# A change to a kernel

A Trainium2 kernel in raw Bass. Each change is traced through the code before it is run; then its result is given, and at the end why.

## The inputs

From the reference program:

~~~python
D_MODEL = 1024
BATCH = 1
SEQ = 256
DEPTH = 2
N_A = DEPTH // 2
N_B = DEPTH - N_A
FOX_HEADS = 16
FOX_HEAD_DIM = D_MODEL // FOX_HEADS
DIFF_HEADS = 8
DIFF_HEAD_DIM = D_MODEL // (2 * DIFF_HEADS)
DIFF_V_DIM = 2 * DIFF_HEAD_DIM
N_EXPERTS = 16
N_GROUPS = 4
EXPERTS_PER_GROUP = N_EXPERTS // N_GROUPS
TOP_K = 2
D_EXPERT = 512
Q_BLOCK = 128
DEEPNORM_ALPHA = (2 * DEPTH) ** 0.25
DEEPNORM_BETA = (8 * DEPTH) ** -0.25
LN_EPS = 1e-5
NEG_INF = -1e30
kernel_name = "yoco_fox_diffattn_grouped_moe_deepnorm_adaln"
_drawn_inputs = setup_inputs
def setup_inputs(seed: int = 0) -> dict:
    key = jax.random.key(seed)
    keys = jax.random.split(key, 32)
    f32 = jnp.float32
    D = D_MODEL
    kd = DIFF_HEADS * DIFF_HEAD_DIM
    def normal(i, shape, scale):
        return scale * jax.random.normal(keys[i], shape, f32)
    x = normal(0, (BATCH, SEQ, D), 1.0)
    c = normal(1, (BATCH, D), 1.0)
    ada_w = normal(2, (DEPTH, D, 6 * D), 0.5 * D ** -0.5)
    ada_b = normal(3, (DEPTH, 6 * D), 0.02)
    ln_attn_g = 1.0 + normal(4, (DEPTH, D), 0.02)
    ln_attn_b = normal(5, (DEPTH, D), 0.02)
    ln_ffn_g = 1.0 + normal(6, (DEPTH, D), 0.02)
    ln_ffn_b = normal(7, (DEPTH, D), 0.02)
    fox_w_in = jnp.concatenate([
        normal(8, (N_A, D, 2 * D), D ** -0.5),
        normal(9, (N_A, D, D), DEEPNORM_BETA * D ** -0.5),
        normal(10, (N_A, D, FOX_HEADS), D ** -0.5),
    ], axis=-1)
    fox_b_f = 3.0 + normal(11, (N_A, FOX_HEADS), 1.0)
    fox_w_o = normal(12, (N_A, D, D), DEEPNORM_BETA * D ** -0.5)
    kv_ada_w = normal(13, (D, 2 * D), 0.5 * D ** -0.5)
    kv_ada_b = normal(14, (2 * D,), 0.02)
    kv_w = jnp.concatenate([
        normal(15, (D, 2 * kd), D ** -0.5),
        normal(16, (D, DIFF_HEADS * DIFF_V_DIM), DEEPNORM_BETA * D ** -0.5),
    ], axis=-1)
    diff_w_q = normal(17, (N_B, D, 2 * kd), D ** -0.5)
    diff_lambda = normal(18, (N_B, 4, DIFF_HEAD_DIM), 0.1)
    diff_norm_g = 1.0 + normal(19, (N_B, DIFF_V_DIM), 0.02)
    diff_w_o = normal(20, (N_B, DIFF_HEADS * DIFF_V_DIM, D), DEEPNORM_BETA * D ** -0.5)
    router_w = normal(21, (D, N_EXPERTS), D ** -0.5)
    router_b = normal(22, (N_EXPERTS,), 0.01)
    moe_w_gate = normal(23, (DEPTH, N_EXPERTS, D, D_EXPERT), D ** -0.5)
    moe_w_up = normal(24, (DEPTH, N_EXPERTS, D, D_EXPERT), D ** -0.5)
    moe_w_down = normal(25, (DEPTH, N_EXPERTS, D_EXPERT, D), DEEPNORM_BETA * D_EXPERT ** -0.5)
    return {"x": x, "c": c, "ada_w": ada_w, "ada_b": ada_b,
            "ln_attn_g": ln_attn_g, "ln_attn_b": ln_attn_b, "ln_ffn_g": ln_ffn_g, "ln_ffn_b": ln_ffn_b,
            "fox_w_in": fox_w_in, "fox_b_f": fox_b_f, "fox_w_o": fox_w_o,
            "kv_ada_w": kv_ada_w, "kv_ada_b": kv_ada_b, "kv_w": kv_w,
            "diff_w_q": diff_w_q, "diff_lambda": diff_lambda, "diff_norm_g": diff_norm_g, "diff_w_o": diff_w_o,
            "router_w": router_w, "router_b": router_b,
            "moe_w_gate": moe_w_gate, "moe_w_up": moe_w_up, "moe_w_down": moe_w_down}
def setup_inputs(seed=0):
    import zlib
    import numpy as np
    out = dict(_drawn_inputs(seed))
    spreads = {}
    factors = {'kv_ada_b': 3.612, 'diff_norm_g': 8.0}
    for name, (base, spread) in spreads.items():
        noise = np.random.default_rng([zlib.crc32(name.encode()), seed]).standard_normal(out[name].shape)
        drawn = base * np.exp(spread * noise) if base else spread * noise
        out[name] = __import__('jax').numpy.asarray(drawn.astype(out[name].dtype))
    for name, factor in factors.items():
        out[name] = (out[name] * factor).astype(out[name].dtype)
    return out
~~~

## The kernel

This version passes the check below. Parts that the changes do not touch are left out, as marked.

~~~python
import math
from contextlib import ExitStack
import concourse.bass as bass
from concourse import mybir
ALU = mybir.AluOpType
ACT = mybir.ActivationFunctionType
AX = mybir.AxisListType
F32 = mybir.dt.float32
I32 = mybir.dt.int32
P = 128
RING = 6
CAP = 64
BIG = 1e30
FAR = 1e33
def build(nc, x, x_t, cols_in, ada_w, ada_b, ln_attn_g, ln_attn_b, ln_ffn_g, ln_ffn_b, fox_w_in, fox_w_f, fox_w_o,
          kv_ada_w, kv_w, diff_w_q, diff_lambda, diff_w_o,
          router_w, router_b, moe_w_gate, moe_w_up, moe_w_down, out):
    DEPTH = ada_b.shape[0]
    _, S, D = x.shape
    NE = router_b.shape[0]
    FE = 512
    HF = 16
    HD = 8
    KC = D // P
    NB = S // P
    NG, EG = 4, 4
    PAIRS = NE // 2
    ALPHA = (2 * DEPTH) ** 0.25
# ... lines 29 to 33 left out
    assert (DEPTH, D, S, NE, FE, HF, HD) == (2, 1024, 256, 16, 512, 16, 8)
    ada_dram = [ada_w[0], kv_ada_w, ada_w[1]]
    N_ADA = {gi: [] for gi in range(7)}
    N_K, N_V, N_Q, N_WO, N_MOE = [[], []], [[], []], [[], []], [[], []], []
    pieces = []
    def ada(gi, *quarters):
        which, group = ((0, 0), (0, 1), (0, 2), (1, 0), (2, 0), (2, 1), (2, 2))[gi]
        for b in quarters:
            col = 2048 * group + 512 * b
            N_ADA[gi].append(len(pieces))
# ... lines 44 to 48 left out
    def experts_pieces():
        N_MOE.append(len(pieces))
        pieces.extend([None] * (3 * NE))
    ada(0, 2, 0, 3, 1)
    cols(N_K[0], fox_w_in, 1024, 0, 1)
    ada(1, 0, 1)
    cols(N_V[0], fox_w_in, 2048, 0)
    ada(1, 2, 3)
    cols(N_V[0], fox_w_in, 2048, 1)
    ada(2, 0, 1)
    cols(N_Q[0], fox_w_in, 0, 0)
    ada(2, 2, 3)
# ... lines 61 to 68 stand in the diff
    ada(5, 2, 3)
    cols(N_V[1], kv_w, 1024, 1)
    ada(6, 0, 1)
    cols(N_Q[1], diff_w_q, 0, 0)
    ada(6, 2, 3)
    cols(N_Q[1], diff_w_q, 0, 1)
    cols(N_WO[1], diff_w_o, 0, 0, 1)
    experts_pieces()
    SPARES = 2
# ... lines 78 to 87 stand in the diff
        TURN.append(turns[s])
        turns[s] += 1
        free.append(s)
    COLS_C, COLS_ADA, COLS_LN, COLS_NORMG, COLS_BF = 0, KC, KC + 7 * 2 * KC, KC + 7 * 2 * KC + 8 * KC, KC + 7 * 2 * KC + 8 * KC + 1
    NCOLS = COLS_BF + 1
    SC = [(0, 1), (2, 0), (3, 1), (4, 1), (6, 0)]
    SH = [(0, 0), (1, 1), (3, 0), (4, 0), (5, 1)]
    M_NORM = (None, 0, 1, 1, 2)
    GATE = [(1, 0), (2, 1), (5, 0), (6, 1)]
    MROW = {1: 0, 2: 1, 3: 0, 4: 2, 5: 0, 6: 1}
    PAIRS_H = HF // 2
    FROWS = 64 + PAIRS_H
    HT_N = (4, 12, 20, 28, 36)
    ARENA = 9690
    with ExitStack() as ctx:
# ... lines 103 to 106 left out
        ring = sb("ring", [P, RING, 4096])
# ... lines 108 to 112 left out
        mrow = sb("mrow", [P, 3, 512])
        gbc = sb("gbc", [P, 2, D])
        spare = sb("spare", [P, 8, 512])
# ... lines 116 to 125 left out
        before = sb("before", [P, P])
# ... lines 127 to 154 left out
        ps = ctx.enter_context(nc.psum_tensor("ps", [P, 8, 512], F32))
# ... lines 156 to 208 left out
        full = [sem(f"full{i}") for i in range(RING + SPARES)]
        used = [sem(f"used{i}") for i in range(RING + SPARES)]
# ... lines 211 to 218 left out
        lw_in = sem("lw_in")
# ... lines 220 to 223 left out
        mc_r = sem("mc_r")
# ... lines 225 to 229 left out
        mod_mm = sem("mod_mm")
        mod_row = sem("mod_row")
# ... lines 232 to 252 left out
        q_ev = sem("q_ev")
# ... lines 254 to 263 left out
        x_ready = sem("x_ready")
# ... lines 265 to 293 left out
        def slot(n):
            return SLOT[n]
        def room(n):
            if SLOT[n] < RING:
                return ring[:, SLOT[n], :]
            if SLOT[n] == RING:
# ... lines 300 to 303 left out
        def landed(eng, n):
            eng.wait_ge(full[SLOT[n]], 16 * (TURN[n] + 1))
        def spent(eng, n):
            eng.wait_ge(used[SLOT[n]], TURN[n] + 1)
# ... lines 308 to 318 left out
        def ada_cols(gi, v=None):
            lo = COLS_ADA + 2 * KC * gi
            return colb[:, lo:lo + 2 * KC] if v is None else colb[:, lo + KC * v:lo + KC * (v + 1)]
        def ln_cols(norm, which):
            lo = COLS_LN + KC * (2 * norm + which)
            return colb[:, lo:lo + KC]
        def wcols(n):
            return room(n).rearrange("p (k n) -> p k n", k=KC)
        def wdown(n):
            return room(n).rearrange("p (k n) -> p k n", k=4)
        def sel(rowno):
# ... lines 330 to 336 stand in the diff
            w = wcols(n)
            for k in ks:
                if k == 0:
                    ins = alu.tensor_scalar(dst, w[:, 0, :], csig[:, 0:1], None, ALU.mult)
                else:
                    ins = alu.scalar_tensor_tensor(out=dst, in0=w[:, k, :], scalar=csig[:, k:k + 1], in1=dst,
                                                   op0=ALU.mult, op1=ALU.add)
                if k < KC - 1:
                    chain(ins)
                else:
                    ins.then_inc(used[slot(n)], 1)
        SMALL = 4
        UNITS0 = 8 + 1 + 4
        GATE_UNIT = 8
        pj_done = {}
        def number_units():
            count = [0]
            def unit(u, last_of):
                if last_of is None:
                    count[0] += 1
                    pj_done[u] = ("pj_mm", count[0])
                else:
                    pj_done[u] = ("piece", last_of)
            for l in range(2):
                for u in range(8):
                    unit(UNITS0 * l + u, N_K[l][u // 4] if u % 4 == 3 else None)
                if l == 0:
                    unit(GATE_UNIT, None)
                for u in range(4):
                    unit((GATE_UNIT + 1, UNITS0 + 8)[l] + u, N_V[l][u // 2] if u % 2 else None)
        number_units()
        def unit_filled(eng, u):
# ... lines 369 to 371 left out
            else:
                spent(eng, val)
        def q_filled(eng, l, c):
            if c % 4 == 3:
                spent(eng, N_Q[l][c // 4])
# ... lines 377 to 382 left out
        def proj_units(l):
            first = (GATE_UNIT + 1, UNITS0 + 8)[l]
            us = [(UNITS0 * l + u, "k", kT[:, u, :]) for u in range(8)]
            if l == 0:
                us += [(GATE_UNIT, "f", None)]
            us += [(first + u, "v", v[:, u % 2, 512 * (u // 2):512 * (u // 2) + 512]) for u in range(4)]
# ... lines 389 to 391 left out
        def _(sp):
            def load(n):
                if TURN[n]:
                    sp.wait_ge(used[SLOT[n]], TURN[n])
                sp.dma_start(room(n), pieces[n]).then_inc(full[slot(n)], 16)
            def expert_loads(l):
                for i in range(PAIRS):
                    for j in range(6):
                        n = N_MOE[l] + 6 * i + j
                        e = 2 * i + (j // 2 if j < 4 else j - 4)
                        w = (moe_w_gate, moe_w_up, moe_w_down)[j % 2 if j < 4 else 2]
                        if TURN[n]:
                            sp.wait_ge(used[SLOT[n]], TURN[n])
                        if 6 * i + j == RING:
                            sp.wait_ge(x_ready, NB * (2 * l + 1))
                        if 6 * i + j == RING + 1:
                            sp.wait_ge(res_mm, l + 1)
                        sp.dma_start(room(n), w[l, e]).then_inc(full[SLOT[n]], 16)
            def gate_bias(norm):
                lo = 2 * D + 3 * D * (norm % 2)
                sp.dma_start(gbc[:, norm % 2, :], ada_b[norm // 2, lo:lo + D].partition_broadcast(P)
                             ).then_inc(gb_in[norm % 2], 16)
            def norm_rows(norm):
                if norm % 2:
                    sp.wait_ge(used[RING], (norm // 2 + 1) * turns[RING] // DEPTH)
                for i, w in enumerate(((ln_attn_g, ln_attn_b), (ln_ffn_g, ln_ffn_b))[norm % 2]):
                    sp.dma_start(lnw[:, i, :], w[norm // 2, :].partition_broadcast(P)).then_inc(lw_in, 16)
            sp.dma_start(colb[:, :], cols_in[:, :]).then_inc(c_in, 16)
            for n in range(N_MOE[0]):
                if n == 2:
                    sp.dma_start(hcols, x_t[:, :, :]).then_inc(x_in, 16)
                if n == N_V[0][1]:
                    for b in range(NB):
                        sp.dma_start(xres[:, b, :], x[0, b * P:(b + 1) * P, :]).then_inc(xr_in, 16)
                    gate_bias(0)
                    gate_bias(1)
                if n == N_WO[0][0]:
                    norm_rows(0)
                if 2 <= n < RING:
                    landed(sp, n - 2)
                load(n)
# ... lines 433 to 441 stand in the diff
                    sp.wait_ge(x_ready, 2 * NB)
                    norm_rows(2)
                load(n)
            expert_loads(1)
            sp.wait_ge(x_ready, 3 * NB)
            norm_rows(3)
            for b in range(NB):
                sp.wait_ge(x_ready, 3 * NB + b + 1)
                sp.dma_start(out[0, b * P:(b + 1) * P, :], h[:, b, :]).then_inc(stored, 16)
            sp.wait_ge(stored, 16 * NB)
        @block.gpsimd
        def _(pool):
# ... lines 454 to 469 left out
            for t, base in enumerate((0, P, 0)):
# ... lines 471 to 486 left out
            def gained(norm):
                pool.wait_ge(lw_in, 32 * (norm + 1))
                pool.wait_ge(xn_r, 4 * (norm + 1))
                for b in (1, 0):
                    link(g.tensor_tensor(xres[:, b, :], h[:, b, :], lnw[:, 0, :], ALU.mult))
                    g.tensor_tensor(xres[:, b, :], xres[:, b, :], lnw[:, 1, :], ALU.add).then_inc(x_ready, 1)
# ... lines 493 to 495 left out
            def windows(l):
# ... lines 497 to 508 left out
                def window(i, j, o):
                    if i:
                        spent(pool, N_MOE[l] + 6 * (i - 1) + 2 * j + 1)
# ... lines 512 to 541 left out
        def _(act):
# ... lines 543 to 549 left out
            act.dma_start(lamin[:, :, :], diff_lambda[0].partition_broadcast(P)).then_inc(small_in, 16)
            def modulated(out, in_, m, k):
                g_, b_ = modulation(m, k)
                return a.activation(out, in_, ACT.Identity, scale=g_, bias=b_)
            def first_turned(half):
                act.wait_ge(x_in, 16)
                act.wait_ge(cols_r, half + 1)
                for k in range(4 * half, 4 * half + 4, 2):
                    modulated(hT[:, k, :], hcols[:, k, :], 0, k).then_inc(ht_ready[0], 1)
            for half in range(2):
# ... lines 560 to 569 stand in the diff
            def turned_again(m):
                act.wait_ge(cols_r, m + 2)
                act.wait_ge(x_ready, NB * (M_NORM[m] + 1))
                for b in range(NB):
                    for k in range(4):
                        modulated(hcols[:, k, b * P:(b + 1) * P], turned_bank(b, k), m, k).then_inc(ht_ready[0], 1)
            def unit_out(u, dst, kind):
                if u % 2:
                    return
                unit_filled(act, u)
                src_ = ps[:, u % 4, 0:S] if kind == "k" else ps[:, u % 4, :]
                a.activation(dst, src_, ACT.Copy).then_inc(pj_ev[0], 1)
            def queries_out(l, c):
                q_filled(act, l, c)
                a.activation(qT[:, c, :], ps[:, 7, 0:S], ACT.Copy, scale=QSCALE * (1.0, -(2.0 ** (c + 1)))[l]).then_inc(q_ev, 1)
            def forget_gate():
                unit_filled(act, GATE_UNIT)
                a.activation(fT, ps[:, 0, 0:S], ACT.Copy).then_inc(f_in, 1)
# ... lines 588 to 598 left out
            def probs_out(T):
                act.wait_ge(pt_mm, T + 1)
                if T >= HF + 4:
                    act.wait_ge(pv_mm, PAIRS_H + T - HF - 3)
                elif T < HF and T >= 4:
                    act.wait_ge(pv_mm, T // 2 - 1)
                bank = 4 + T % 2 if T < HF else 4
                a.activation(pT[:, T % 4, :], ps[:, bank, 0:3 * P], ACT.Copy).then_inc(pt_ev[0], 1)
            def squares(hd):
                act.wait_ge(pv_mm, PAIRS_H + hd + 1)
# ... lines 609 to 613 left out
            def heads_turned(q, bank):
                act.wait_ge(ot_mm, q + 1)
                a.activation(hT[:, 2 * q:2 * q + 2, :].rearrange("p a b -> p (a b)"), ps[:, bank, :],
                             ACT.Copy, scale=normg).then_inc(ot_ev[0], 1)
# ... lines 618 to 620 left out
            def experts(l):
                def overflow(i, j):
                    n = act.value_load(tabn[0:1, bass.ds(i * 2 + j, 1)], min_val=0, max_val=ROUNDS)
                    b = act.value_load(tabb[0:1, bass.ds(i * 2 + j, 1)], min_val=0, max_val=2 * NE * ROUNDS)
                    with act.If(n > 0):
                        with act.Fori(b, b + n) as g:
                            act.wait_ge(o_pe, g * 5 + 1)
                            a.activation(ogu, ps[:, 6, :], ACT.Copy).then_inc(o_act, 1)
# ... lines 629 to 635 left out
                for i in range(PAIRS):
                    n0 = N_MOE[l] + 6 * i
                    q = i + 8 * l
                    overflow(i, 0)
                    spent(act, n0 + 1)
                    a.activation(gu[:, 0, :], ps[:, 4, :], ACT.Copy).then_inc(gu_ev[0], 1)
# ... lines 642 to 645 left out
                    spent(act, n0 + 3)
                    a.activation(gu[:, 1, :], ps[:, 5, :], ACT.Copy).then_inc(gu_ev[1], 1)
# ... lines 648 to 654 left out
                    unit_out(u, dst, kind)
            queries_out(0, 0)
            for p in range(PAIRS_H + 2):
                if p + 1 < PAIRS_H:
                    queries_out(0, p + 1)
                if p >= 2:
                    probs_out(2 * (p - 2))
                if p < PAIRS_H:
                    exps(2 * p)
# ... lines 664 to 672 stand in the diff
            for (u, kind, dst) in us[:8]:
                unit_out(u, dst, kind)
            turned_again(3)
            for (u, kind, dst) in us[8:]:
                unit_out(u, dst, kind)
            act.wait_ge(lam_r, 1)
            a.activation(lam2[:, 2:4], lam2[:, 0:2], ACT.Exp).then_inc(lam_r, 1)
            act.wait_ge(normg_r, 1)
            queries_out(1, 0)
# ... lines 682 to 703 left out
        def _(dve):
# ... lines 705 to 722 left out
            for half in range(2):
                link(d.tensor_reduce(fsum[:, 64 * half:64 * half + PAIRS_H],
                                     by_head[:, PAIRS_H * half:PAIRS_H * (half + 1), :], AX.X, ALU.add))
            d.tensor_reduce(ssum[:, :], ident[:, :].rearrange("p (s e) -> p e s", s=4)[:, 0:NE, :],
                            AX.X, ALU.add).then_inc(strips_r, 1)
            d.tensor_scalar(identa[:, :], ident[:, :], ALPHA, None, ALU.mult).then_inc(strips_r, 1)
            def modulated(out, in_, m, k):
                g_, b_ = modulation(m, k)
                return d.tensor_scalar(out, in_, g_, b_, ALU.mult, ALU.add)
            def share(gi, j, ks=range(KC)):
                if j == 0 and gi in (2, 6):
# ... lines 734 to 744 stand in the diff
                turned_ = ps[:, bank, :].rearrange("p (k j r) -> p j k r", k=4, j=4)[:, :, :, 0]
                cols_ = ada_cols(gi).rearrange("p (j k) -> p j k", j=4)
                d.tensor_tensor(cols_, cols_, turned_, ALU.add).then_inc(mc_r, 1)
                dve.wait_ge(mc_r, gi)
            def gate_row(norm, bank):
                dve.wait_ge(gate_mm, norm + 1)
                dve.wait_ge(gb_in[norm % 2], 16 * (norm // 2 + 1))
                d.scalar_tensor_tensor(out=gbc[:, norm % 2, :],
                                       in0=ps[:, bank:bank + 2, :].rearrange("p a b -> p (a b)"), scalar=1.0,
                                       in1=gbc[:, norm % 2, :], op0=ALU.add, op1=ALU.add).then_inc(gr_r, 1)
                dve.wait_ge(gr_r, norm + 1)
            def fold_cols(m):
                g_, b_ = modc[:, m, 0, :], modc[:, m, 1, :]
                link(d.tensor_tensor(g_, ln_cols(M_NORM[m], 0), ada_cols(*SC[m]), ALU.mult))
                link(d.tensor_tensor(b_, ln_cols(M_NORM[m], 1), ada_cols(*SC[m]), ALU.mult))
                d.tensor_tensor(b_, b_, ada_cols(*SH[m]), ALU.add).then_inc(cols_r, 1)
                dve.wait_ge(cols_r, m + 2)
            def first_cols(half):
                lo = 4 * half
                for which, (gi, v_) in enumerate((SC[0], SH[0])):
# ... lines 765 to 783 left out
            def turned_again(m):
                dve.wait_ge(x_ready, NB * (M_NORM[m] + 1))
# ... lines 786 to 801 left out
            def soft(H, bias, factor):
                t = H % 4
                dve.wait_ge(s_mm, H + 1)
                for q, (lo, hi) in enumerate(((0, P), (P, 3 * P))):
# ... lines 806 to 837 left out
            def diff_norm(hd):
# ... lines 839 to 843 left out
                for q, (lo, hi) in enumerate(((0, P), (P, 3 * P))):
# ... lines 845 to 868 left out
            def last_normed(norm, b):
# ... lines 870 to 873 left out
                d.scalar_tensor_tensor(out=h[:, b, :], in0=h[:, b, :], scalar=st[:, 8 + b:9 + b], in1=lnw[:, 1, :],
                                       op0=ALU.mult, op1=ALU.add).then_inc(x_ready, 1)
            def y_ready(norm, b, s_):
# ... lines 877 to 879 left out
                elif b == 0:
                    dve.wait_ge(y_mm, l + 1)
                else:
                    spent(dve, N_WO[l][s_])
            def post_norm(norm):
                if norm:
                    dve.wait_ge(x_ready, NB * norm)
# ... lines 887 to 915 left out
            def route(l):
# ... lines 917 to 954 left out
                link(d.tensor_tensor(t3(10), ahead, offs[:, 0:NE].unsqueeze(1).broadcast_to([P, NB, NE]), ALU.add))
                link(d.scalar_tensor_tensor(out=rt[:, 10, :], in0=rt[:, 10, :], scalar=1.0, in1=rt[:, 6, :],
                                            op0=ALU.add, op1=ALU.mult))
                link(d.tensor_reduce(ends[:, 0, :], t3(10), AX.X, ALU.max))
                link(d.tensor_reduce(ends[:, 1, :], t3(10), AX.X, ALU.add))
                link(d.tensor_tensor(ends[:, 2, :], ends[:, 1, :], ends[:, 0, :], ALU.subtract))
                dve.wait_ge(slots_r, l + 1)
                for b in range(NB):
                    link(d.tensor_scalar(pick[:, b, :], slots, ends[:, 2, b:b + 1], None, ALU.is_equal))
# ... lines 964 to 970 stand in the diff
                link(d.tensor_copy(tabo[:, :], offs[0:1, 0:NE]))
                tot = tot48[0:1, 2 * NE:3 * NE]
                link(d.tensor_scalar(cnt[:, 0, :], tot, float(CAP) + 0.5, None, ALU.is_gt))
                for r in range(2, ROUNDS + 1):
                    link(d.tensor_scalar(cnt[:, 1, :], tot, r * float(CAP) + 0.5, None, ALU.is_gt))
                    link(d.tensor_tensor(cnt[:, 0, :], cnt[:, 0, :], cnt[:, 1, :], ALU.add))
                link(d.memset(cnt[:, 2, :], 1.0))
                start = 0.0 if l == 0 else cnt[:, 5, 0:1]
                link(d.tensor_tensor_scan(cnt[:, 3, :], cnt[:, 2, :], cnt[:, 0, :], start, ALU.mult, ALU.add))
# ... lines 980 to 984 left out
            def experts(l):
# ... lines 986 to 998 left out
                def gated(out, lo, bank, done):
                    for q, part_ in enumerate((slice(0, CAP), slice(CAP, P))):
# ... lines 1001 to 1031 left out
                for i in range(PAIRS):
                    n0 = N_MOE[l] + 6 * i
# ... lines 1034 to 1042 left out
                    spent(dve, n0 + 4)
                    gated(y, 0, 4, y_ev[0])
                    spent(dve, n0 + 5)
                    gated(y, CAP, 5, y_ev[1])
            for half in range(2):
                spent(dve, N_ADA[0][2 * half + 1])
# ... lines 1049 to 1055 left out
                ins = d.tensor_reduce(lam2[:, t:t + 1], lamt[:, :], AX.X, ALU.add)
                if t == 0:
                    link(ins)
                else:
                    ins.then_inc(lam_r, 1)
            for (u, kind, dst) in proj_units(0):
                if u != GATE_UNIT:
                    unit_out(u, dst, kind)
                if u == GATE_UNIT + 1:
                    mod_rows(1)
# ... lines 1066 to 1080 stand in the diff
                if p < PAIRS_H:
                    for t in (2 * p, 2 * p + 1):
                        if t >= 4:
                            dve.wait_ge(pt_mm, t - 3)
                        soft(t, maskf, -1.0)
                if 1 <= p <= PAIRS_H:
                    fox_norm(2 * p - 2)
                    fox_norm(2 * p - 1)
                if p < 2:
                    share(2, 3, range(4 * p, 4 * p + 4))
                if p >= 3:
                    pair_out(p - 3)
                if p in (5, 6):
# ... lines 1094 to 1114 stand in the diff
                if (u - UNITS0) in (1, 3, 5):
                    share(5, (u - UNITS0) // 2)
            turned_again(3)
            share(5, 3)
            for (u, kind, dst) in us[8:10]:
                unit_out(u, dst, kind)
            mod_rows(5)
            share(6, 0)
            share(6, 1)
            for (u, kind, dst) in us[10:]:
                unit_out(u, dst, kind)
            mod_cols(5, 4)
            gate_row(2, 5)
            share(6, 2)
# ... lines 1129 to 1132 left out
            for p in range(HD):
                slope = (2.0 ** (-8.0 * (p + 1) / HD))
                if p == 3:
                    mod_rows(6)
# ... lines 1137 to 1144 left out
                if p < 3:
                    share(6, 3, ((0, 1, 2), (3, 4, 5), (6, 7))[p])
                elif p < HD - 1:
# ... lines 1148 to 1157 left out
            mod_cols(6, 7)
            gate_row(3, 5)
            fold_cols(4)
            post_norm(2)
            turned(4)
            route(1)
            experts(1)
            post_norm(3)
        @block.tensor
        def _(pe):
# ... lines 1168 to 1175 stand in the diff
                    for j, n in enumerate(ns):
                        mm = t.matmul(ps[32 * j:32 * j + 32, mod_bank(gi), :], crep[:, k, :], wcols(n)[:, k, :],
                                      start=(k == 0), stop=(k == KC - 1))
                        if k == KC - 1:
                            mm.then_inc(used[slot(n)], 1)
# ... lines 1181 to 1189 stand in the diff
                    pe.wait_ge(q_ev, PAIRS_H + 5)
                for j in quarters:
                    mm = t.matmul(ps[32 * j:32 * j + 32, mod_bank(gi), :], ones[:, 0:32], acc[:, j, :],
                                  start=True, stop=True)
                mm.then_inc(mod_mm, 1)
            def idle_work(n, bank):
                for _ in range(n):
                    t.matmul(ps[:, bank, 0:3 * P], ones[:, :], maskf[:, :], start=True, stop=True)
            def first_modulation():
                pe.wait_ge(consts, 9)
                idle_work(3, 0)
                pe.wait_ge(strips_r, 3)
                pe.wait_ge(csil, 2)
                for at, n in enumerate(N_ADA[0]):
# ... lines 1204 to 1208 left out
                    mm.then_inc(used[slot(n)], 1)
# ... lines 1210 to 1214 left out
                    if at < 3:
                        idle_work((4, 6, 3)[at], at + 1)
            def turn_mod(gi, bank):
                pe.wait_ge(mod_row, gi)
                for kk in range(4):
                    mm = t.transpose(ps[:, bank, kk * P:(kk + 1) * P], mrow[:, MROW[gi], kk * P:(kk + 1) * P], ident[:, :])
                mm.then_inc(mt_mm, 1)
            def spread_gate(norm, bank):
                gi, v_ = GATE[norm]
                pe.wait_ge(mod_row, gi)
                for q in range(2):
                    mm = t.matmul(ps[:, bank + q, :], sel(32 * (2 * v_ + q)), mrow[:, MROW[gi], :], start=True, stop=True)
# ... lines 1227 to 1240 stand in the diff
            def stream_turned(m):
# ... lines 1242 to 1247 stand in the diff
                    else:
                        pe.wait_ge(pj_ev[u % 2], pj_even(u - 3) if u % 2 == 0 else pj_odd(u - 3))
            def turned_units(u, ns, src):
                for piece in ns:
                    landed(pe, piece)
                    for cc in range(4):
                        unit_free(u)
                        for k in range(KC):
                            mm = t.matmul(ps[:, u % 4, 0:S], wcols(piece)[:, k, cc * P:(cc + 1) * P], src[:, k, :],
                                          start=(k == 0), stop=(k == KC - 1))
                        mm.then_inc(used[slot(piece)] if cc == 3 else pj_mm, 1)
                        u += 1
                return u
            def natural_units(u, ns):
                for piece in ns:
                    landed(pe, piece)
                    for b in range(NB):
                        unit_free(u)
                        for k in range(KC):
                            mm = t.matmul(ps[:, u % 4, :], hT[:, k, b * P:(b + 1) * P], wcols(piece)[:, k, :],
                                          start=(k == 0), stop=(k == KC - 1))
                        mm.then_inc(used[slot(piece)] if b == 1 else pj_mm, 1)
                        u += 1
                return u
            def query_unit(l, c, src):
                n = N_Q[l][c // 4]
                if c % 4 == 0:
                    landed(pe, n)
# ... lines 1276 to 1282 stand in the diff
                mm.then_inc(used[slot(n)] if c % 4 == 3 else q_mm, 1)
            def scores(G, chunk, forgetting):
                if G >= 2:
                    pe.wait_ge(mx, 4 * (G - 1))
                banks = [ps[:, 2 * (G % 2) + half, :] for half in range(2)]
                rows = [slice(0, 64), slice(64, P)]
                if forgetting:
                    for half in range(2):
                        one = 64 * half + chunk
# ... lines 1292 to 1301 left out
            def turn_probs(T, buf, pn_count):
                pe.wait_ge(pn, pn_count)
                bank = 4 + T % 2
                if T >= HF:
                    bank = 4
                    pe.wait_ge(pt_ev[0], PAIRS_H + T - HF)
                elif T >= 2:
                    pe.wait_ge(pt_ev[T % 2], T // 2)
                for q in range(3):
                    mm = t.transpose(ps[:, bank, q * P:(q + 1) * P], lg[:, buf, q * P:(q + 1) * P], ident[:, :])
                mm.then_inc(pt_mm, 1)
            def fox_values(p):
                for half in range(2):
# ... lines 1315 to 1320 stand in the diff
                             start=True, stop=True)
                for half in range(2):
                    lo, hh = 64 * half, 2 * p + half
                    mm = t.matmul(ps[lo:lo + 64, 6, P:S], v[:, 1, 64 * hh:64 * hh + 64], pT[:, hh % 4, S:S + P],
                                  start=False, stop=True, skip_group_check=True)
                mm.then_inc(pv_mm, 1)
            def diff_values(hd):
                T = HF + hd
                bank = 5 + hd % 2
                pe.wait_ge(pt_ev[0], PAIRS_H + hd + 1)
                if hd >= 2:
                    pe.wait_ge(o_ev, PAIRS_H + hd - 1)
# ... lines 1333 to 1336 left out
            def turn_heads(q, bank=7):
                pe.wait_ge(o_ev, PAIRS_H + 2 * q + 2)
                if q == 0:
                    pe.wait_ge(q_ev, 2 * PAIRS_H)
                elif bank == 4:
                    pe.wait_ge(pt_ev[0], PAIRS_H + HD)
# ... lines 1343 to 1349 left out
            def out_part(l, b, s_, ks):
# ... lines 1351 to 1354 left out
                if KC - 1 in ks:
                    if b == 0 and s_ == 1:
                        mm.then_inc(y_mm, 1)
                    if b == 1:
                        mm.then_inc(used[slot(n)], 1)
            def out_weights(l, count):
                pe.wait_ge(wo_r, 4 * l + count)
            def scored(G):
                pe.wait_ge(mx, 4 * (G + 1))
# ... lines 1364 to 1370 stand in the diff
                for kk in range(2):
                    for strip in range(4):
                        k = 4 * kk + strip
                        mm = t.matmul(ps[32 * strip:32 * strip + 32, 2, 0:S], rw[:, k, :], hT[:, k, :],
                                      start=(kk == 0), stop=(kk == 1))
                mm.then_inc(rt_mm, 1)
                pe.wait_ge(lt_r, l + 1)
                for b in range(NB):
# ... lines 1379 to 1385 stand in the diff
                residual(l, 1)
                pe.wait_ge(rt_mask, l + 1)
                m0, m1, both = rt[:, 6, 0:NE], rt[:, 6, NE:2 * NE], rt[:, 6, :]
                at = 64
                t.matmul(ps[:, 1, at:at + 2 * NE], before[:, :], both, start=True, stop=True)
                t.matmul(ps[:, 1, at + NE:at + 2 * NE], ones[:, :], m0, start=False, stop=True, skip_group_check=True)
# ... lines 1392 to 1398 stand in the diff
                pe.wait_ge(x_ready, 2 * NB * l + 2 - b)
                for q in range(2):
                    mm = t.matmul(ps[:, 2 * b + q, :], identa[:, :], xres[:, b, q * 512:q * 512 + 512],
                                  start=True, stop=True)
                return mm
            def zeroed(banks):
                for bank in banks:
                    t.matmul(ps[:, bank, :], ones[:, :], y[:, 0:512], start=True, stop=True)
            def experts(l):
                def gather():
                    def part_(k, b):
                        return t.matmul(ps[:, gather_bank(k), :], h[:, b, k * P:(k + 1) * P], pick[:, b, :],
                                        start=(b == 0), stop=(b == NB - 1))
# ... lines 1412 to 1418 stand in the diff
                        if k >= 4:
                            pe.wait_ge(xs_ev[k % 2], 4 * l + (k - 4) // 2 + 1)
                            part_(k, 0)
                        part_(k, 1).then_inc(ga_mm, 1)
                def gate_up(i, j, lhs, bank, ks):
                    ng = N_MOE[l] + 6 * i + 2 * j
                    nu = ng + 1
                    for k in ks:
                        t.matmul(ps[0:CAP, bank, :], lhs(k), wcols(ng)[:, k, :], start=(k == 0), stop=(k == KC - 1))
                        mm = t.matmul(ps[CAP:P, bank, :], lhs(k), wcols(nu)[:, k, :], start=(k == 0), stop=(k == KC - 1))
                    return mm
                def down(i, j, lhs, bank):
                    n = N_MOE[l] + 6 * i + 4 + j
# ... lines 1432 to 1438 left out
                def overflow(i, j):
                    n = pe.value_load(tabn[0:1, bass.ds(i * 2 + j, 1)], min_val=0, max_val=ROUNDS)
                    b = pe.value_load(tabb[0:1, bass.ds(i * 2 + j, 1)], min_val=0, max_val=2 * NE * ROUNDS)
                    with pe.If(n > 0):
                        with pe.Fori(b, b + n) as g:
                            k = g * 8
                            pe.wait_ge(o_win, g + 1)
                            landed(pe, N_MOE[l] + 6 * i + 2 * j)
                            landed(pe, N_MOE[l] + 6 * i + 2 * j + 1)
# ... lines 1448 to 1457 left out
                            landed(pe, N_MOE[l] + 6 * i + 4 + j)
# ... lines 1459 to 1467 left out
                for i in range(PAIRS):
                    n0 = N_MOE[l] + 6 * i
# ... lines 1470 to 1481 left out
                    gate_up(i, 1, lambda k: xw[:, 1, k, :], 5, (0,)).then_inc(used[slot(n0)], 1)
                    gate_up(i, 1, lambda k: xw[:, 1, k, :], 5, (1,)).then_inc(used[slot(n0 + 1)], 1)
# ... lines 1484 to 1490 left out
                    add_back(0, 0, putT, y).then_inc(used[slot(n0 + 2)], 1)
                    add_back(0, 1, putT, y).then_inc(used[slot(n0 + 3)], 1)
# ... lines 1493 to 1500 left out
                    down(i, 0, lambda f: aT[:, 0, f * CAP:(f + 1) * CAP], 4).then_inc(used[slot(n0 + 4)], 1)
# ... lines 1502 to 1507 left out
                    down(i, 1, lambda f: aT[:, 1, f * CAP:(f + 1) * CAP], 5).then_inc(used[slot(n0 + 5)], 1)
# ... lines 1509 to 1527 left out
            mod_sum(1)
            natural_units(u, N_V[0][1:])
            turn_mod(1, 4)
            spread_gate(0, 5)
            query_unit(0, 0, hT)
            query_unit(0, 1, hT)
            pe.wait_ge(pj_ev[0], pj_even(UNITS0))
            pe.wait_ge(pj_ev[1], pj_odd(UNITS0))
            pe.wait_ge(f_steps, 1)
            pe.wait_ge(mc_r, 1)
            pe.wait_ge(gr_r, 1)
# ... lines 1539 to 1552 stand in the diff
            scored(PAIRS_H - 2)
            out_weights(0, 2)
            out_part(0, 0, 0, range(0, 4))
# ... lines 1556 to 1562 stand in the diff
            scored(PAIRS_H - 1)
            out_part(0, 1, 0, range(0, 4))
            fox_values(PAIRS_H - 1)
            out_weights(0, 4)
            for b in range(NB):
# ... lines 1568 to 1574 stand in the diff
                    out_part(0, b, s_, range(4, KC))
            turn_stream(0)
            route(0)
# ... lines 1578 to 1583 stand in the diff
            u = natural_units(u, N_V[1][1:])
            stream_turned(3)
            turn_mod(5, 4)
            spread_gate(2, 5)
            query_unit(1, 0, hcols)
            query_unit(1, 1, hcols)
            pe.wait_ge(pj_ev[0], pj_even(2 * UNITS0 - 1))
            pe.wait_ge(pj_ev[1], pj_odd(2 * UNITS0 - 1))
            pe.wait_ge(mc_r, 5)
            pe.wait_ge(gr_r, 3)
            for p in range(HD):
                if 1 <= p < HD - 1:
                    query_unit(1, p + 1, hcols)
                if p == 3:
                    mod_sum(6)
# ... lines 1599 to 1602 left out
                scores(PAIRS_H + p, p, False)
# ... lines 1604 to 1607 left out
            scored(PAIRS_H + HD - 2)
# ... lines 1609 to 1613 left out
            scored(PAIRS_H + HD - 1)
# ... lines 1615 to 1633 left out
            turn_mod(6, 7)
# ... lines 1635 to 1681 left out
def kernel(**inputs):
# ... lines 1683 to 1693 left out
    for i, (shape, dtype) in enumerate(_OUTS):
# ... lines 1695 to 1699 left out
~~~

## The check

Each version is built for the chip and then run in the instruction-level simulator with its race detector on. The run must end, and the outputs must be finite and agree with the reference within bounds. A version can fail by a data race, a semaphore race, a deadlock, NaN or inf, wrong values, a read of memory that it has not written, or a refusal by the build. The simulator fills memory that was never written with NaN and refuses most reads of bytes that still belong to an earlier tile.

## Change 1, to the kernel above

~~~diff
--- before.py
+++ after.py
@@ -61,8 +61,8 @@
     cols(N_Q[0], fox_w_in, 0, 1)
     ada(3, 0, 1, 2, 3)
     cols(N_WO[0], fox_w_o, 0, 0, 1)
+    experts_pieces()
     ada(4, 0, 1, 2, 3)
-    experts_pieces()
     cols(N_K[1], kv_w, 0, 0, 1)
     ada(5, 0, 1)
     cols(N_V[1], kv_w, 1024, 0)
@@ -78,10 +78,10 @@
     SLOT, TURN = [], []
     turns, free = [0] * (RING + SPARES), list(range(RING))
     for n in range(len(pieces)):
-        for first in N_MOE:
+        for l, first in enumerate(N_MOE):
             if n == first + RING:
                 free = [RING + i for i in range(SPARES)] + free
-            if n == first + 3 * NE - SPARES:
+            if n == first + 3 * NE - (0, SPARES)[l]:
                 free = [s for s in free if s < RING]
         s = free.pop(0)
         SLOT.append(s)
@@ -330,7 +330,7 @@
             return ident[:, rowno:rowno + 1].broadcast_to([P, P])
         SUMS = {1: 1, 2: 2, 5: 3, 6: 4}
         def mod_bank(gi):
-            return 0 if gi == 4 else 7
+            return {2: 6, 3: 0}.get(gi, 7)
         def weigh(eng, alu, chain, gi, j, dst, ks):
             n = N_ADA[gi][j]
             landed(eng, n)
@@ -433,9 +433,10 @@
             expert_loads(0)
             sp.wait_ge(xn_r, 4)
             gate_bias(2)
-            sp.wait_ge(x_ready, NB)
-            norm_rows(1)
             for n in range(N_MOE[0] + 3 * NE, N_MOE[1]):
+                if n == N_ADA[5][0]:
+                    sp.wait_ge(x_ready, NB)
+                    norm_rows(1)
                 if n == N_WO[1][0]:
                     sp.wait_ge(xn_r, 8)
                     gate_bias(3)
@@ -560,10 +561,16 @@
                 spent(act, N_ADA[0][2 * half])
                 a.activation(parts[:, 2 * half, :], ps[:, 2 * half, :], ACT.Copy).then_inc(part_ev[0], 1)
                 first_turned(half)
+            def mod_row_out(gi):
+                for n in N_ADA[gi]:
+                    spent(act, n)
+                a.activation(mrow[:, MROW[gi], :], ps[:, mod_bank(gi), :], ACT.Copy).then_inc(mod_row, 1)
             def turned(m):
                 norm = M_NORM[m]
                 act.wait_ge(cols_r, m + 2)
                 for b in range(NB):
+                    if m == 2 and b:
+                        mod_row_out(4)
                     act.wait_ge(ht_mm, 4 * norm + 2 * b + 1)
                     for k in range(4):
                         modulated(hT[:, k, b * P:(b + 1) * P], turned_bank(b, k), m, k).then_inc(ht_ready[0], 1)
@@ -664,9 +671,7 @@
                     exps(2 * p + 1)
             turned(1)
             router_exp(0)
-            for n in N_ADA[4]:
-                spent(act, n)
-            a.activation(mrow[:, MROW[4], :], ps[:, mod_bank(4), :], ACT.Copy).then_inc(mod_row, 1)
+            mod_row_out(3)
             experts(0)
             turned(2)
             us = proj_units(1)
@@ -734,11 +739,7 @@
                     dve.wait_ge(mod_mm, SUMS[gi - 1])
                 weigh(dve, d, heap, gi, j, acc[:, j, :], ks)
             def mod_rows(gi):
-                if gi in (3, 4):
-                    for n in N_ADA[gi]:
-                        spent(dve, n)
-                else:
-                    dve.wait_ge(mod_mm, SUMS[gi])
+                dve.wait_ge(mod_mm, SUMS[gi])
                 d.tensor_copy(mrow[:, MROW[gi], :], ps[:, mod_bank(gi), :]).then_inc(mod_row, 1)
             def mod_cols(gi, bank):
                 dve.wait_ge(mt_mm, gi)
@@ -964,7 +965,7 @@
                     d.scalar_tensor_tensor(out=pick[:, b, :], in0=slots, scalar=ends[:, 0, b:b + 1], in1=pick[:, b, :],
                                            op0=ALU.is_equal, op1=ALU.add).then_inc(picked, 1)
                 if l == 0:
-                    mod_cols(4, 5)
+                    mod_cols(3, 5)
                 link(d.scalar_tensor_tensor(out=rt[:, 9, :], in0=tot48[:, 0:2 * NE], scalar=1.0, in1=rt[:, 6, :],
                                             op0=ALU.add, op1=ALU.mult))
                 link(d.tensor_scalar(pos[:, :, 0:NE], t3(9), -1.0, None, ALU.add))
@@ -1066,15 +1067,16 @@
                 if u in (1, 3, 5, 7):
                     share(1, u // 2)
                 if u == GATE_UNIT + 1:
-                    share(2, 0)
+                    share(2, 0, range(4))
                     forget_gate()
+                    share(2, 0, range(4, KC))
                 if u == GATE_UNIT + 2:
                     share(2, 1)
             mod_cols(1, 4)
             gate_row(0, 5)
             share(2, 2)
             for p in range(PAIRS_H + 3):
-                if p == 2:
+                if p == 3:
                     mod_rows(2)
                 if 2 <= p < PAIRS_H + 2:
                     probs_out(2 * (p - 2) + 1)
@@ -1094,21 +1096,20 @@
                     gate_weights(0, 0, p - 5)
                 if p == PAIRS_H:
                     gate_weights(0, 1, 0)
-                    mod_rows(3)
                     gate_weights(0, 1, 1)
             nothing_added()
             mod_cols(2, 4)
-            mod_cols(3, 7)
             gate_row(1, 5)
-            for m in (1, 2):
-                fold_cols(m)
+            fold_cols(1)
             post_norm(0)
             turned(1)
             route(0)
-            fold_cols(3)
+            fold_cols(2)
             experts(0)
             post_norm(1)
             turned(2)
+            mod_cols(4, 3)
+            fold_cols(3)
             us = proj_units(1)
             for (u, kind, dst) in us[:8]:
                 unit_out(u, dst, kind)
@@ -1168,8 +1169,6 @@
             t = nc.tensor
             def mod_product(gi, ks=range(KC)):
                 ns = N_ADA[gi]
-                if gi == 3:
-                    pe.wait_ge(q_ev, PAIRS_H)
                 for n in ns:
                     landed(pe, n)
                 for k in ks:
@@ -1181,9 +1180,7 @@
             def mod_sum(gi, quarters=range(4)):
                 for j in quarters:
                     spent(pe, N_ADA[gi][j])
-                if gi == 2:
-                    pe.wait_ge(q_ev, 4)
-                elif gi == 5:
+                if gi == 5:
                     for s_ in range(2):
                         pe.wait_ge(ht_ready[s_], HT_N[3])
                 elif gi == 6:
@@ -1227,14 +1224,18 @@
                 mm.then_inc(gate_mm, 1)
             def turn_stream(norm):
                 if norm == 1:
-                    idle_work(4, 7)
+                    mod_product(4, range(0, 5))
                 for b in range(NB):
                     if b and norm == 0:
-                        mod_product(4, range(0, 2))
+                        mod_product(3, range(0, 2))
+                    if b and norm == 1:
+                        mod_product(4, range(5, KC))
                     if b and norm == 2:
                         zeroed((0, 1, 0))
                     for s_ in range(2):
                         pe.wait_ge(xn_r, 4 * norm + 2 * b + s_ + 1)
+                        if norm == 1 and b and s_:
+                            pe.wait_ge(mod_row, 4)
                         for k in range(4 * s_, 4 * s_ + 4):
                             mm = t.transpose(turned_bank(b, k), h[:, b, k * P:(k + 1) * P], ident[:, :])
                         mm.then_inc(ht_mm, 1)
@@ -1242,6 +1243,8 @@
                 for s_ in range(2):
                     pe.wait_ge(ht_ready[s_], HT_N[m])
             def unit_free(u):
+                if u == UNITS0 + 3:
+                    pe.wait_ge(mc_r, 4)
                 if u >= 4 and u - UNITS0 not in (0, 1, 2, 3):
                     if u - 4 == GATE_UNIT:
                         pe.wait_ge(f_steps, 1)
@@ -1276,7 +1279,7 @@
                 at = PAIRS_H * l + c
                 if at:
                     pe.wait_ge(q_ev, at)
-                pe.wait_ge(mod_row, (1 if c < 4 else 2, 5 if c < 5 else 6)[l])
+                pe.wait_ge(mod_row, (1, 5 if c < 5 else 6)[l])
                 for k in range(KC):
                     mm = t.matmul(ps[:, 7, 0:S], wcols(n)[:, k, (c % 4) * P:(c % 4 + 1) * P], src[:, k, :],
                                   start=(k == 0), stop=(k == KC - 1))
@@ -1315,6 +1318,8 @@
                     pe.wait_ge(pt_ev[half], p + 1)
                 if p:
                     pe.wait_ge(o_ev, p)
+                else:
+                    pe.wait_ge(mod_row, 2)
                 for half in range(2):
                     lo, hh = 64 * half, 2 * p + half
                     t.matmul(ps[lo:lo + 64, 6, 0:S], v[:, 0, 64 * hh:64 * hh + 64], pT[:, hh % 4, 0:S],
@@ -1364,7 +1369,7 @@
             def route(l):
                 m = (1, 4)[l]
                 if l == 0:
-                    mod_product(4, range(2, 4))
+                    mod_product(3, range(2, 4))
                 else:
                     zeroed((0, 1))
                 stream_turned(m)
@@ -1379,7 +1384,7 @@
                     mm = t.matmul(ps[:, 1, b * NE:(b + 1) * NE], lT[:, b * P:(b + 1) * P], ssum[:, :], start=True, stop=True)
                 mm.then_inc(rt_mm, 1)
                 if l == 0:
-                    mod_product(4, range(4, KC))
+                    mod_product(3, range(4, KC))
                     zeroed((6, 7, 6, 7))
                 else:
                     zeroed((0, 6, 7, 0, 6, 7, 0, 6))
@@ -1392,7 +1397,7 @@
                 t.matmul(ps[:, 1, at + 2 * NE:at + 3 * NE], ones[:, :], m0, start=True, stop=False)
                 t.matmul(ps[:, 1, at + 2 * NE:at + 3 * NE], ones[:, :], m1, start=False, stop=True).then_inc(rt_mm, 1)
                 if l == 0:
-                    turn_mod(4, 5)
+                    turn_mod(3, 5)
                 pe.wait_ge(tot_r, l + 1)
                 zeroed((1, 1))
             def residual(l, b):
@@ -1412,7 +1417,7 @@
                     pe.wait_ge(picked, NB * l + 1)
                     for k in range(4):
                         if l == 0 and k == 3:
-                            pe.wait_ge(mc_r, 4)
+                            pe.wait_ge(mc_r, 3)
                         part_(k, 0)
                     pe.wait_ge(picked, NB * l + 2)
                     for k in range(KC):
@@ -1539,14 +1544,12 @@
             for p in range(PAIRS_H):
                 if 1 <= p < PAIRS_H - 1:
                     query_unit(0, p + 1, hT)
-                if p == 2:
-                    mod_sum(2)
-                if p == PAIRS_H - 1:
-                    mod_product(3, range(0, 4))
                 if p >= 2:
                     for T in (2 * p - 4, 2 * p - 3):
                         turn_probs(T, T % 4, 2 * (T + 1))
                 scores(p, p, True)
+                if p == 2:
+                    mod_sum(2)
                 if p >= 3:
                     fox_values(p - 3)
             pe.wait_ge(o_ev, 4)
@@ -1556,7 +1559,6 @@
             for T in (HF - 4, HF - 3):
                 turn_probs(T, T % 4, 2 * (T + 1))
             fox_values(PAIRS_H - 3)
-            mod_product(3, range(4, KC))
             for T in (HF - 2, HF - 1):
                 turn_probs(T, T % 4, 2 * (T + 1))
             fox_values(PAIRS_H - 2)
@@ -1568,7 +1570,6 @@
                 out_part(0, b, 1, range(0, 4))
             pe.wait_ge(o_ev, PAIRS_H)
             turn_mod(2, 4)
-            turn_mod(3, 7)
             spread_gate(1, 5)
             for b in range(NB):
                 for s_ in range(2):
@@ -1578,6 +1579,7 @@
             experts(0)
             turn_stream(1)
             stream_turned(2)
+            turn_mod(4, 3)
             u = turned_units(UNITS0, N_K[1], hT)
             u = natural_units(u, N_V[1][:1])
             mod_sum(5)
~~~

### Trace

1. The diff, hunk by hunk.
- Pieces: `experts_pieces()` for layer 0 moves ahead of `ada(4, ...)`.
- Slots: in layer 0 the spares (slots 6, 7) leave at `first + 48` instead of `first + 46`. This alters TURN and `turns`.
- `mod_bank`: gi 2 to bank 6, gi 3 to bank 0, the rest to bank 7.
- SP: `norm_rows(1)` moves to just before the load of `N_ADA[5][0]`.
- ACT: `mod_row_out` copies gi 3 after `router_exp(0)` and gi 4 inside `turned(2)`.
- DVE: `mod_rows` loses its gi 3/4 branch. `mod_cols(3,5)` goes in `route(0)`, `mod_cols(4,3)` after `turned(2)`, and the folds are spread out. `share(2,0)` is split. `mod_rows(2)` moves to p == 3.
- PE: gi 3 takes gi 4's old place. `mod_product(4)` enters `turn_stream(1)`. `turn_mod(4, 3)` is added, with a `mc_r` wait in `unit_free`. `mod_sum(2)` follows `scores`. `fox_values(0)` waits on `mod_row` 2.

2. Slot arithmetic. `RING` = 6 and NE = 16, so a layer has 48 expert pieces. At `first + 6` the spares go to the front of `free`, and eight slots then rotate. Slot 6 takes offsets 6, 14, 22, 30, 38 and, newly, 46. Slot 7 takes 7, 15, ..., 39 and 47. Layer 0 therefore uses slot 6 six times. Layer 1 still stops at offset 46, giving 6 to 38, which is five uses. `turns[RING]` becomes 11, where it was 10.

3. Who depends on `turns[RING]`? `norm_rows` has `sp.wait_ge(used[RING], (norm // 2 + 1) * turns[RING] // DEPTH)`. For norm 1 that is 1 * 11 // 2 = 5. Six uses occur in layer 0, so the wait no longer covers the sixth. For norm 3 it is 22 // 2 = 11, which is right.

4. What is the sixth use? Offset 46 = 6*7 + 4 is the down matrix of pair 7, expert 0. It is read by `down(7, 0)`, which performs `used[slot(n0 + 4)]`. The body of `room` for slot 6 is left out. The only thing `norm_rows` writes is `lnw`, so the odd-norm wait on `used[RING]` points to `lnw` lying in slot 6. `expert_loads` agrees: its first spare load waits on `x_ready`, which `gained` raises after reading `lnw`.

5. Does the later position of `norm_rows(1)` supply the missing order? SP first loads ada(4) (four pieces) and N_K[1] (two). The six ring slots then free hold offsets 40 to 45, oldest first, so those loads wait for offsets 40..45. Offset 45 is n0 + 3 of pair 7, and its `used` comes from `add_back(0, 1, putT, y)`, printed ahead of `down(i, 0, ...)`. `sp.wait_ge(x_ready, NB)` was met by norm 0. SP may thus issue the `lnw` DMAs while `down(7, 0)` is pending, or even while the DMA of piece 46 is in flight. Given the alias, this is an unordered write against PE reads of the weight.

6. Could the spare's own landing save it? SP issued piece 46 earlier on the same queue, but the Trainium skill's DMA page says that a DMA is not ordered behind an earlier one without its completion semaphore. It would not cover the PE read anyway.

7. `turn_mod(4, 3)`: it waits `mod_row` >= 4 and transposes into bank 3, raising `mt_mm`. DVE's `mod_cols(4, 3)` reads `ps[:, 3, :]` and then raises `mc_r` to 4. PE goes straight on to `turned_units(UNITS0, N_K[1], hT)`. `UNITS0 = 8 + 1 + 4` = 13 and the output bank is `u % 4`:
- unit 13: bank 1
- unit 14: bank 2
- unit 15: bank 3
- unit 16: bank 0

8. Is the new wait placed on the unit that reuses bank 3? It reads `if u == UNITS0 + 3: pe.wait_ge(mc_r, 4)`, so it fires at u = 16, whose bank is 0. Unit 15 is UNITS0 + 2. For it the other test, `u - UNITS0 not in (0, 1, 2, 3)`, is false, so `unit_free(15)` waits on nothing.

9. Can anything else order unit 15 behind `mod_cols(4, 3)`? Units 13 to 15 need `landed` of the first N_K[1] piece, a DMA that depends on `used` of offset 44 only. `stream_turned(2)` precedes `turn_mod` and waits on `ht_ready`, which comes from `turned(2)`, before `mod_cols`. The evacuation of unit 13 comes after `mod_cols` on DVE, but PE does not wait for it before unit 15. Hence `ps[:, 3, 0:S]` is written with `start=(k == 0)` while DVE may still be reading the transposes. It is both a bytes race and a same-bank access by two engines; the PSUM page of the Trainium skill says the hardware does not arbitrate that and raises a collision. The columns of gi 4 could also be corrupted.

10. gi 2 in bank 6: `spread_gate(0, 5)` used banks 5 and 6, and PE waits `gr_r` 1 before the head loop. `mod_sum(2)` runs at the end of p = 2. `mod_rows(2)` reads at DVE p = 3, and `fox_values(0)` at PE p = 3 has `pe.wait_ge(mod_row, 2)` before its write. DVE's wait `SUMS[2]` = 2 is met at p = 2, and the shares finish at p = 1. No cycle here, and bank 6 is covered. With gi 2 off bank 7, `query_unit` rightly needs only `mod_row` 1.

11. gi 3 in bank 0 follows the points gi 4 used before: products in `turn_stream(0)` and `route(0)`, copied by ACT after `router_exp(0)`. `turn_mod(3, 5)` waits `mod_row` 3; `mod_cols(3, 5)` gives `mc_r` 3, and `gather` waits for 3. `fold_cols(2)` needs gi 3 only (`SC[2]`, `SH[2]`) and comes after it.

12. gi 4 in `turn_stream(1)`: SP needs only `used` of offsets 40..43, all raised in `experts(0)`, so the pieces land. PE finishes the product before b = 1, s_ = 1; ACT copies at `if m == 2 and b`, having needed only `ht_mm` 5 for b = 0. `pe.wait_ge(mod_row, 4)` is then met, so no deadlock. `MROW[4]` = 2 is a free row. `fold_cols(3)` follows `mod_cols(4, 3)`, and `cols_r` rises in order 3, 4, 5.

13. Weighing. The build and the semaphores look complete, and no cycle appears. Two places lack order. The `lnw` load behind `used[RING]` >= 5 comes earlier in the run but rests on an alias inferred from unprinted lines. Bank 3 rests wholly on printed lines: the guard sits on unit 16 (bank 0), while unit 15 overwrites bank 3. Either would most likely be reported by the race detector, so a data race is forecast.

Verdict before the run: it fails with a data race (chance of passing: 4 in 100).

### Result

The version failed with a data race.

~~~text
RaceCondition: Single-core race (core 0)
WRITE(spare) without proper synchronization with prior op WRITE(spare) that updates full6 to 96, but this WRITE only waited on full6 >= 80. Both are SDMA packets (numbered per (queue, engine) ring, over the whole run, in the order their producers registered them): prior is packets on HWDGE queue of SP (qSPDynamicHW) engines 0,1,2,3,4,5,6,7,8,9,10,11,12,13,14,15 (#78 on engine 0); current is packets on HWDGE queue of SP (qSPDynamicHW) engines 0,1,2,3,4,5,6,7,8,9,10,11,12,13,14,15 (#87 on engine 0): same ring (engine 0), but no packet from #78 up to (not including) #87 carries DMB or WB, and a b [cut]
Prior Instruction I-199 :  SP DMACopy wait:S[used6]>=5 out=[dt.float32@spare_set:[[4096, 128], [1, 4096]]] in=[dt.float32@in_moe_w_down_dram_set+7340032:[[4096, 128], [1, 4096]]] queue=qSPDynamicHW mode=Copy oob_is_err=True cce_op=AluOpType.bypass single_packet=False ant_dge_precooked=True  update:S[full6]+=16
Current Instruction I-218 :  SP DMACopy wait:S[used6]>=5 out=[dt.float32@spare_set:[[4096, 128], [1, 1024]]] in=[dt.float32@in_ln_ffn_g_dram_set:[[0, 128], [1, 1024]]] queue=qSPDynamicHW mode=Copy oob_is_err=True cce_op=AluOpType.bypass single_packet=False ant_dge_precooked=True  update:S[lw_in]+=16
~~~

## Trying a fix

Steps 3 to 6 found this. I-199 loads expert 14 (7340032 = 14 * 524288), raising full6 to 96; I-218 loads ln_ffn_g after used6 >= 5. Rounding 11 / 2 up asks 6, then 11. Steps 8 and 9's misplaced bank 3 guard moves to unit 15 too.

~~~diff
--- before.py
+++ after.py
@@ -414,5 +414,5 @@
             def norm_rows(norm):
                 if norm % 2:
-                    sp.wait_ge(used[RING], (norm // 2 + 1) * turns[RING] // DEPTH)
+                    sp.wait_ge(used[RING], ((norm // 2 + 1) * turns[RING] + 1) // DEPTH)
                 for i, w in enumerate(((ln_attn_g, ln_attn_b), (ln_ffn_g, ln_ffn_b))[norm % 2]):
                     sp.dma_start(lnw[:, i, :], w[norm // 2, :].partition_broadcast(P)).then_inc(lw_in, 16)
@@ -1244,5 +1244,5 @@
                     pe.wait_ge(ht_ready[s_], HT_N[m])
             def unit_free(u):
-                if u == UNITS0 + 3:
+                if u == UNITS0 + 2:
                     pe.wait_ge(mc_r, 4)
                 if u >= 4 and u - UNITS0 not in (0, 1, 2, 3):
~~~

A sixth `used[RING]` follows `down(7, 0)` and its landing, so both `lnw` loads come after them. Its inputs are queued earlier, so SP cannot deadlock. `mc_r` 4 needs only `turn_mod(4, 3)`, already issued before unit 15. The remaining risk is an alias of slot 7, now used at offset 47, or a bank choice in left-out lines; the later DVE waits likely cover both. Chance of passing: 85 in 100.

The patched version passed the check.

The run confirms that the two hunks together pass; no chip run was made. The first cures the `spare` fault: SP waits for `down(7, 0)`, which is needed order. The bank 3 hunk was not tested alone; it orders unit 15 behind `mod_cols(4, 3)`, which reads the same bank. Rounding up fits 6 and 5 uses, but another split could break it. The remark in the try on slot 7, the bank choice and the later DVE waits guesses at left-out lines.

## Why change 1 failed

The rule is that a later DMA write must be ordered behind an earlier one to the same bytes, as by a wait that follows from the earlier one's completion semaphore; one queue does not by itself order their writes. It comes from the Trainium skill's DMA page and the message. A wait on `used` that stands for a layer's last use must therefore ask for all the uses up to the end of that layer: here 6, then 11.

The kernel before the change had five uses per layer, and 10 // 2 = 5 was exact.

A chip can be harmed: the norm rows and the weight write the same bytes with no order, and `down(7, 0)` may read overwritten weights (not run).

The trace in hindsight. Steps 2, 3 and 5 decided it, and they hold: six uses, 11 // 2 = 5, and offset 46 as the exposed load.

Step 4 inferred from left-out lines that `lnw` lies in slot 6; the message settles it, as the later copy into `spare` takes `in_ln_ffn_g`. Step 6, that landing is not ordered by the shared queue, is what the message reports between the two writes; the read by PE is not named there.

The second fault, bank 3 (steps 7 to 9), is not named in the message, and no run showed it alone. From the printed lines it holds: the wait fires at unit 16, bank 0, while unit 15 is bank 3. The patched version moves the wait to unit 15, so the guard stands on the unit that reuses the bank.

To carry over. When a change makes the use counts of a recycled slot differ between layers, recompute every wait that divides the total count evenly. When a guard is tied to one unit, check that its bank is the one being reused.
